# A change to a kernel

A Trainium2 kernel in Tile. Each change is traced through the code before it is run; then its result is given, and at the end why.

## The inputs

From the reference program:

~~~python
D_MODEL = 1024
BATCH = 1
SEQ = 512
DEPTH = 2
GRID_W = 64
CTX_LEN = 256
EPS = 1e-6
NEG_INF = -1e30
MIX_WIDTH = D_MODEL
A_GROUPS = 4
A_CHUNK = 128
A_WIDTH = MIX_WIDTH // 2
A_GDIM = A_WIDTH // A_GROUPS
B_HEADS = 8
B_WIDTH = MIX_WIDTH - A_WIDTH
B_HDIM = B_WIDTH // B_HEADS
NA_ROWS = 8
NA_COLS = 16
NA_QCB = NA_COLS
NA_KCB = 2 * NA_COLS
C_HEADS = 16
C_KV_HEADS = 4
C_HDIM = D_MODEL // C_HEADS
C_QBLOCK = 128
ROPE_THETA = 10000.0
D_FF = 2816
CONV_W = 3
N_EVEN = (DEPTH + 1) // 2
N_ODD = DEPTH // 2
IN_AB = 2 * A_WIDTH + 3 * B_WIDTH
IN_C = (C_HEADS + 2 * C_KV_HEADS) * C_HDIM
HEAD_DIM = 64
MLA_HEADS = 6
MLA_NOPE = 64
MLA_ROPE = 32
MLA_V = 64
MLA_QK = MLA_NOPE + MLA_ROPE
Q_LORA = 256
KV_LORA = 128
SWA_HEADS = 6
SWA_KV_HEADS = 2
SWA_GROUP = SWA_HEADS // SWA_KV_HEADS
WINDOW = 128
SB_HEADS = 4
BLOCK = 128
NUM_BUCKETS = 32
MAX_DISTANCE = 128
MLA_WIDTH = MLA_HEADS * MLA_V
SWA_WIDTH = SWA_HEADS * HEAD_DIM
SB_WIDTH = SB_HEADS * HEAD_DIM
def setup_inputs(seed=0):
    out = dict(first_inputs(seed))
    for name, value in second_inputs(seed + 1).items():
        if name != "x":
            out[name + "_2"] = value
    return out
def setup_inputs(seed=0):
    import zlib
    import numpy as np
    out = dict(_drawn_inputs(seed))
    spreads = {}
    factors = {'a_b_s': 2.946,
     'a_v_g': 5.291,
     'b_rpb': 5.953,
     'c_q_g': 8.0,
     'c_k_g': 8.0,
     'conv_b': 5.393,
     'q_a_norm_2': 8.0,
     'mla_q_norm_2': 8.0,
     'mla_k_norm_2': 8.0,
     'swa_q_norm_2': 7.894,
     'swa_k_norm_2': 8.0,
     'sinks_2': 200.0,
     'rel_bias_2': 2.862}
    for name, (base, spread) in spreads.items():
        noise = np.random.default_rng([zlib.crc32(name.encode()), seed]).standard_normal(out[name].shape)
        drawn = base * np.exp(spread * noise) if base else spread * noise
        out[name] = __import__('jax').numpy.asarray(drawn.astype(out[name].dtype))
    for name, factor in factors.items():
        out[name] = (out[name] * factor).astype(out[name].dtype)
    return out
~~~

## The kernel

This version passes the check below. Parts that the changes do not touch are left out, as marked.

~~~python
import heapq
from contextlib import ExitStack
import numpy as np
import concourse.bass as bass
import concourse.tile as tile
from concourse import mybir
from concourse._compat import with_exitstack
F32 = mybir.dt.float32
F32R = mybir.dt.float32r
I32 = mybir.dt.int32
AF = mybir.ActivationFunctionType
ALU = mybir.AluOpType
# ... lines 13 to 63 left out
def _consts():
# ... lines 65 to 75 left out
    inv = (np.float32(10000.0) ** (-np.arange(16, dtype=np.float32) / np.float32(16))).astype(np.float32)
# ... lines 77 to 85 left out
def weave(main, fill, r=1.0):
    acc = 0.0
    live = True
    for d in main:
        acc += r * d
        while live and acc > 0.0:
            c = next(fill, None)
            live = c is not None
            acc -= c or 0.0
    for _ in fill:
        pass
def chain(*gens):
    for g in gens:
        yield from g
def alternate(*gens):
    live = list(gens)
    while live:
        live = [g for g in live if next(g, live) is not live]
def staged(items, cost=0.5):
    depth = max(len(i) for i in items)
    for s in range(len(items) + depth - 1):
        for i in range(s, s - depth, -1):
            if 0 <= i < len(items) and s - i < len(items[i]):
                items[i][s - i]()
        yield cost
LAG = {
    ("tensor", "tensor"): 0.0, ("tensor", "vector"): 200.0, ("tensor", "scalar"): 200.0, ("vector", "tensor"): 205.0,
    ("vector", "vector"): 128.0, ("vector", "scalar"): 130.0, ("scalar", "tensor"): 230.0, ("scalar", "vector"): 142.0,
    ("scalar", "scalar"): 145.0,
}
TABLES = {"Exp": "e", "Tanh": "et", "Silu": "st", "Sigmoid": "gt", "Sin": "s"}
class _Tile:
    __slots__ = ("tag", "shape", "dtype", "name", "real", "writes", "reads", "ops", "left", "alloc", "slot", "end", "flat")
    def __init__(self, tag, shape, dtype, name, flat=False):
        self.tag, self.shape, self.dtype, self.name, self.flat = tag, shape, dtype, name, flat
        self.real = None
        self.writes, self.reads, self.ops = [], [], []
        self.alloc, self.slot, self.end = False, None, 0.0
class _View:
    __slots__ = ("t", "ap", "steps")
    def __init__(self, t, ap, steps=()):
        self.t, self.ap, self.steps = t, ap, steps
    def _to(self, f):
        return _View(self.t, f(self.ap), self.steps + (f,))
    def __getitem__(self, k):
        return self._to(lambda a: a[k])
    def rearrange(self, s, **kw):
        return self._to(lambda a: a.rearrange(s, **kw))
    def bitcast(self, d):
        return self._to(lambda a: a.bitcast(d))
    def unsqueeze(self, i):
        return self._to(lambda a: a.unsqueeze(i))
    def to_broadcast(self, s):
        return self._to(lambda a: a.to_broadcast(s))
    @property
    def shape(self):
        return self.ap.shape
    @property
    def dtype(self):
        return self.ap.dtype
    def real(self):
        a = self.t.real
        for f in self.steps:
            a = f(a)
        return a
    def box(self):
        if self.t.flat:
            return 0, 1, 0, 1 << 40
        w = 1
        for n in self.t.shape[1:]:
            w *= n
        p0, c0 = divmod(self.ap.offset, w)
        dims = self.ap.ap
        lo = hi = c0
        for s, n in dims[1:]:
            if s < 0:
                lo += s * (n - 1)
            else:
                hi += s * (n - 1)
        return p0, p0 + (dims[0][1] if dims[0][0] else 1), lo, hi + 1
    def free(self):
        n = 1
        for _, c in self.ap.ap[1:]:
# ... lines 169 to 175 stand in the diff
    def __getattr__(self, name):
        return lambda *a, **k: self.s.add(self.eng, name, a, k)
class _Program:
    ENG = ("tensor", "vector", "scalar", "sync", "gpsimd")
    def __init__(self, tc):
        self.tc = tc
        self.ops = []
# ... lines 183 to 188 stand in the diff
        for e in self.ENG:
            setattr(self, e, _Engine(self, e))
    def tag(self, tag, cap, space=None):
        self.caps[tag] = cap
        self.spaces[tag] = space
    def tile(self, tag, shape, dtype, name):
        if tag not in self.caps:
            self.tag(tag, 1)
        key = tuple(shape), dtype
        if key not in self.shapes:
            self.shapes[key] = self.scratch.dram_tensor(f"v{len(self.shapes)}", list(shape), dtype).ap()
# ... lines 200 to 210 stand in the diff
            outs.append(ins.pop())
# ... lines 212 to 218 stand in the diff
                continue
            t = v.t
            if self.spaces[t.tag] == "psum":
                psum = True
                b = (0, 128, 0, 1 << 40)
# ... lines 224 to 234 stand in the diff
        inside = lambda x: p0 <= x[1] and x[2] <= p1 and c0 <= x[3] and x[4] <= c1
        for x in t.writes:
            if x[0] is not o and hit(x) and not (w and t.flat):
                o.pre[x[0].i] = x[0]
        if w:
            for x in t.reads:
                if x[0] is not o and hit(x):
                    o.pre[x[0].i] = x[0]
            if not t.flat:
                t.writes = [x for x in t.writes if not inside(x)]
            t.reads = [x for x in t.reads if not inside(x)]
# ... lines 246 to 283 stand in the diff
    def tails(self):
        tail = [0.0] * len(self.ops)
        for o in reversed(self.ops):
            dma = o.eng in ("sync", "gpsimd")
            tail[o.i] = o.cost + (o.lag + 1200.0 if dma else 0.0) + max(
                (tail[q.i] + self.lag(o.eng, q.eng) for q in o.post), default=0.0)
        return tail
    def order(self, prio=None, window=6000):
        ops = self.ops
        N = len(ops)
        for o in ops:
            o.n, o.ready, o.prio = len(o.pre), 0.0, o.i if prio is None else prio[o.i]
        live = {t: np.zeros(N + 2, np.int32) for t in self.caps}
        slots = {t: [(0.0, i) for i in range(n)] for t, n in self.caps.items()}
        for t in self.made:
            t.alloc, t.end = False, 0.0
            if t.ops:
                t.left = [o.i for o in t.ops]
                live[t.tag][t.left[0]:t.left[-1] + 1] += 1
        for t, a in live.items():
            assert a.max() <= self.caps[t], (t, int(a.max()), int(a.argmax()))
        done = bytearray(N + 1)
        free = {e: 0.0 for e in self.ENG}
        pend = {e: [] for e in self.ENG}
        avail = {e: [] for e in self.ENG}
        parked = {t: [] for t in self.caps}
        far = []
        first = 0
        dma = 0.0
        table = None
        push, pop = heapq.heappush, heapq.heappop
        def enter(o):
            if o.i > first + window:
                push(far, o.i)
            else:
                push(pend[o.eng], (o.ready, o.prio, o.i))
        for o in ops:
            if o.n == 0:
                enter(o)
        out = []
        while len(out) < N:
            best = None
            for e in self.ENG:
                if avail[e]:
                    t = free[e]
                elif pend[e]:
                    t = max(free[e], pend[e][0][0])
                else:
                    continue
                if best is None or t < best[0]:
# ... lines 334 to 339 stand in the diff
                push(av, (x[1], x[2]))
            if not av:
                continue
            o = ops[pop(av)[1]]
            ok = True
            for x in o.tiles:
                if x.alloc:
                    continue
                a = x.left[0]
                if a > first and live[x.tag][first:a].max() >= self.caps[x.tag]:
                    parked[x.tag].append(o)
                    ok = False
                    break
                s = slots[x.tag]
                if s[0][0] > t:
                    push(pe, (s[0][0], o.prio, o.i))
                    ok = False
                    break
            if not ok:
                continue
            for x in o.tiles:
                if not x.alloc:
                    x.alloc = True
                    x.slot = pop(slots[x.tag])[1]
                    a = x.left[0]
                    if a > first:
                        live[x.tag][first:a] += 1
            cost = o.cost
            if o.table is not None and (table is None or table not in o.table):
                cost += 1300.0
                table = o.table[0]
            o.start = t
            free[e] = o.end = t + cost
            if e in ("sync", "gpsimd"):
                dma = max(o.end + 1100.0, dma) + o.lag
                o.end = dma
            out.append(o)
            done[o.i] = 1
            for x in o.tiles:
                x.end = max(x.end, o.end)
                l = x.left
                if len(l) == 1:
                    l.pop()
                    live[x.tag][first:o.i + 1] -= 1
                    push(slots[x.tag], (x.end + 250.0, x.slot))
                else:
                    b = l[-1]
                    l.remove(o.i)
                    if b != o.i:
                        continue
                    live[x.tag][l[-1] + 1:b + 1] -= 1
                if parked[x.tag]:
                    for q in parked[x.tag]:
                        push(avail[q.eng], (q.prio, q.i))
                    parked[x.tag] = []
            for q in o.post:
                q.ready = max(q.ready, o.end + self.lag(e, q.eng))
                q.n -= 1
                if q.n == 0:
                    enter(q)
            if o.i == first:
                while done[first]:
                    first += 1
                while far and far[0] <= first + window:
                    q = ops[pop(far)]
                    push(pend[q.eng], (q.ready, q.prio, q.i))
                for tg in parked:
                    for q in parked[tg]:
                        push(avail[q.eng], (q.prio, q.i))
                    parked[tg] = []
        self.out = out
        return max(o.end for o in out)
    def schedule(self):
        for o in self.ops:
            for p in o.pre.values():
                p.post.append(o)
        return self.order()
    def emit(self, ctx):
        tc = self.tc
        sb = ctx.enter_context(tc.tile_pool(name="sb", bufs=1))
        ps = ctx.enter_context(tc.tile_pool(name="ps", bufs=1, space=PSUM))
        dr = ctx.enter_context(tc.tile_pool(name="dr", bufs=1, space=bass.MemoryType.DRAM))
        pool = {None: sb, "psum": ps, "dram": dr}
        real = lambda v: v.real() if isinstance(v, _View) else v
        ctx.enter_context(tc.manual_schedule())
        for o in sorted(self.out, key=lambda o: (o.start, o.i)):
# ... lines 426 to 432 stand in the diff
        self.specs = []
        self.st = {}
        self.hl = {}
        self.nl = 0
        self.ns = 0
        self.i = 0
    def add(self, key, ap, n, cols=256, g=False):
        self.specs.append((key, ap, n, cols, g))
    def load_to(self, i):
        while self.nl < min(i, len(self.specs)):
            _, ap, n, _, _ = self.specs[self.nl]
            t = self.s.tc.tile("ws", [P, 2048], F32, "ws")
            self.s.nc.sync.dma_start(t[:, :n], ap)
            self.st[self.nl] = t
            self.nl += 1
    def phases(self, i):
        self.load_to(i + 1)
        assert i == self.ns
        self.ns += 1
        nc = self.s.nc
        _, _, n, cols, gen = self.specs[i]
        t = self.st.pop(i)
        if gen:
            return self.phases_g(i, t, n, cols)
        hi = self.s.tc.tile("wh", [P, 2048], F32R, "wh")
        lo = self.s.tc.tile("wl", [P, 2048], F32R, "wl")
        v = lambda a: a[:, :n].rearrange("p (k c) -> p k c", c=cols)
        w = cols // 2
        self.hl[i] = [[v(x)[:, k] for k in range(n // cols)] for x in (hi, lo)]
        def h(j):
            sl = slice(j * w, (j + 1) * w)
            nc.scalar.activation(v(hi)[:, :, sl], v(t)[:, :, sl], AF.Copy)
        def l(j):
            sl = slice(j * w, (j + 1) * w)
            nc.vector.tensor_tensor(v(lo)[:, :, sl], v(t)[:, :, sl], v(hi)[:, :, sl].bitcast(F32), ALU.subtract)
        def last():
            l(1)
            self.load_to(i + 3)
        return [lambda: h(0), lambda: (h(1), l(0)), last]
    def phases_g(self, i, t, n, cols):
        s = self.s
        parts = [s.hl("wg") for _ in range(n // 512)]
        m = 512 // cols
        self.hl[i] = [[parts[k // m][x][:, (k % m) * cols:(k % m + 1) * cols] for k in range(n // cols)] for x in (0, 1)]
        out = []
        for j, (h, l) in enumerate(parts):
            src = t[:, j * 512:(j + 1) * 512]
            out.append(lambda h=h, l=l, src=src: s.split(h, l, src))
        out.append(lambda: self.load_to(i + 3))
        return out
    def split_to(self, i):
        while self.ns < min(i, len(self.specs)):
            for f in self.phases(self.ns):
                f()
    def get(self, key, ahead=True):
        i = self.i
        self.i += 1
        assert self.specs[i][0] == key, (self.specs[i][0], key)
        self.split_to(i + 1)
        if ahead:
            self.load_to(i + 3)
            self.split_to(i + 2)
        return self.hl.pop(i)
    def ahead(self):
        self.split_to(self.i + 2)
    def ahead_phases(self):
        i = self.i + 1
        return self.phases(i) if i == self.ns and i < len(self.specs) else []
class _K:
    def __init__(self, tc, I, out, dbg):
        self.tc = tc
        self.nc = tc
        self.I = I
        self.out = out
        self.dbg = dbg or {}
        self.bg = []
        self.bgq = []
        self.carry = 0.0
        for t, n in (("g", NG), ("ld", NLD), ("X", 8), ("ws", 2), ("wh", 2), ("wl", 2), ("s8", 40), ("s32", 14), ("s64", 2)):
            tc.tag(t, n)
        tc.tag("b", 8, "psum")
        tc.tag("ybd", 1, "dram")
        tc.tag("t5d", 1, "dram")
        self.W = _Weights(self)
    def mm(self, name="mm"):
        return self.tc.tile("b", [P, 512], F32, name)
    def mm2(self, name="U"):
        return [self.mm(name) for _ in range(2)]
    def g(self, name, dtype=F32):
        return self.tc.tile("g", [P, 512], dtype, name)
    def ld(self, name, dtype=F32):
        return self.tc.tile("ld", [P, 512], dtype, name)
    def small(self, n, name, dtype=F32):
        w = 8 if n <= 8 else 32 if n <= 32 else 64
        return self.tc.tile(f"s{w}", [P, w], dtype, name)[:, :n]
    def const(self, shape, name):
        return self.tc.tile(name, shape, F32, name)
    def vec(self, n, a=0, w=None):
        o, ww = VEC[n]
        return self.vecs[:, o + a:o + a + (w or ww - a)]
    def row(self, n, a=0, w=None):
        o, ww = ROW[n]
        return self.rows[:, o + a:o + a + (w or ww - a)]
    def con(self, n, a=0, w=None):
        o, ww = CON[n]
        return self.cons[:, o + a:o + a + (w or ww - a)]
    def dump(self, name, ap, idx=None):
        if name in self.dbg:
            d = self.dbg[name]
            d = d if idx is None else d[idx]
            if ap.dtype != F32:
                ap = ap.bitcast(F32)
            self.nc.sync.dma_start(d, ap)
    def run_bg(self, budget):
        self.carry += budget
        while self.bg and self.carry > 0:
            while len(self.bgq) < 3 and len(self.bgq) < len(self.bg):
                f = self.bg[len(self.bgq)][0]
                self.bgq.append(f() if f else None)
            _, fn, cost = self.bg.pop(0)
            a = self.bgq.pop(0)
            fn(a) if a is not None else fn()
            self.carry -= cost
        if not self.bg:
# ... lines 557 to 565 stand in the diff
        a = self.small(n, "ra")
        b = self.small(n, "rb")
        out.append(y)
        nc.vector.tensor_scalar(a.bitcast(I32), v.bitcast(I32), 1, None, ALU.logical_shift_right)
        yield 0.1
        nc.vector.tensor_scalar(y.bitcast(I32), a.bitcast(I32), -1.0, 1597463007.0, ALU.mult, ALU.add)
        yield 0.1
        for _ in range(3):
            nc.vector.tensor_tensor(a, y, y, ALU.mult)
            yield 0.1
            nc.vector.scalar_tensor_tensor(b, a, -0.5, v, ALU.mult, ALU.mult)
            yield 0.1
            nc.vector.scalar_tensor_tensor(y, b, 1.5, y, ALU.add, ALU.mult)
            yield 0.1
    def rsqrt(self, v, n):
        out = []
        self.run(self.g_rsqrt(v, n, out))
        return out[0]
    def stat_p(self, acc):
        nt = acc.shape[-1] // P
        p = self.mm("st")
        for t in range(nt):
            self.nc.tensor.matmul(p[:, 2 * t:2 * t + 2], acc[:, t * P:(t + 1) * P], self.con("one"), start=True, stop=True)
        return p[:, :2 * nt]
    def g_stat(self, p, n, out):
        nt = p.shape[-1] // 2
        v = self.small(4, "rv")[:, :nt]
        self.nc.vector.tensor_scalar(
            v, p.rearrange("p (t u) -> p t u", u=2)[:, :, 0], 1.0 / n, EPS, ALU.mult, ALU.add)
        yield 0.1
        yield from self.g_rsqrt(v, nt, out)
    def stat_b(self, r):
        nt = r.shape[-1]
        p = self.mm("rb")
        for t in range(nt):
            self.nc.tensor.transpose(p[:, t * P:(t + 1) * P], r[:, t:t + 1].to_broadcast([P, P]), self.con("ident"))
        return p[:, :nt * P]
    def g_row(self, acc, n):
        p = self.stat_p(acc)
        yield 1.2
        out = []
        for i, _ in enumerate(self.g_stat(p, n, out)):
            if i % 6 == 5:
                yield 1.2
        rb = self.stat_b(out[0])
        yield 1.2
        row = self.g("row")[:, :acc.shape[-1]]
        self.nc.scalar.activation(row, rb, AF.Copy)
        yield 0.2
        return row
    def sq_acc(self, acc, x, first):
        nc = self.nc
        if first:
            nc.scalar.activation(acc, x, AF.Square)
        else:
            n = x.shape[-1]
            q = self.g("sq")[:, :n]
            nc.scalar.activation(q, x, AF.Square)
            nc.vector.tensor_tensor(acc, acc, q, ALU.add)
    def apply_items(self, X, rb, A, B, his, los, sl):
        nc = self.nc
        n = sl.stop - sl.start
        def item(k):
            u = []
            def a():
                u.append(self.g("u")[:, :n])
                nc.vector.scalar_tensor_tensor(u[0], X[k][:, sl], A[:, k:k + 1], rb, ALU.mult, ALU.mult)
                nc.scalar.activation(his[k][:, sl], u[0], AF.Identity, bias=B[:, k:k + 1])
            def b():
                nc.vector.scalar_tensor_tensor(
                    los[k][:, sl], u[0], B[:, k:k + 1], his[k][:, sl].bitcast(F32), ALU.add, ALU.subtract)
            return [a, b]
        return [item(k) for k in range(KT)]
    def update_items(self, X, o, rb, G, acc2, sl):
        nc = self.nc
        n = sl.stop - sl.start
        def item(k):
            q, u = [], []
            def z():
                u.append(self.g("u")[:, :n])
# ... lines 646 to 677 left out
    def boundary(self, tail, X, acc, A, B, his, los, first=None, upd=None, fill=None, early=0, rate=0.6):
# ... lines 679 to 703 left out
        def more(c):
            while fill is not None and c > 0:
                d = next(fill, None)
                if d is None:
# ... lines 708 to 719 left out
        if upd is None:
# ... lines 721 to 764 left out
        for _ in range(KT):
# ... lines 766 to 768 left out
        if fill is not None:
# ... lines 770 to 778 left out
    def mod_tasks(self, key, rows, outs, bias, blocks):
# ... lines 780 to 785 left out
        def comp(t, b):
            for i, (c, o) in enumerate(zip(rows, outs)):
                a = self.small(2, "mda")
                for j in range(2):
                    dst = t[j] if i == len(outs) - 1 else self.g("wmj")
                    nc.vector.scalar_tensor_tensor(
                        dst, t[j], 1.0, c[j], ALU.mult, ALU.mult, accum_out=a[:, j:j + 1])
# ... lines 793 to 822 left out
    def times(self, name, a, b):
        t = self.const([P, KT], name)
        if isinstance(b, float):
# ... lines 826 to 829 left out
    def g_lazy(self, gen):
# ... lines 831 to 838 left out
        while True:
            flush()
            g = next(gen, None)
            if g is None:
# ... lines 843 to 848 left out
    def g_proj_f(self, key, streams, post, step=1.2, k0=0):
        hi, lo = self.W.get(key)
        nc = hi[0].shape[1] // P
        def gen():
            for c in range(nc):
                cs = slice(c * P, (c + 1) * P)
                for si, (xh, xl, n) in enumerate(streams):
                    p = self.mm()[:, :n]
                    nk = len(xh)
                    cost = 0.0
                    for k in range(nk):
                        self.mm3(p, hi[k][:, cs], lo[k][:, cs], xh[k], xl[k], k == 0, k == nk - 1)
                        cost += 3 * n / 2400
                        if cost >= step and k < nk - 1:
                            yield cost, ()
                            cost = 0.0
                    phs = [post(c, si, p)]
                    if c == nc - 1 and si == len(streams) - 1:
                        phs.append(self.W.ahead_phases())
                    yield cost, phs
        yield from self.g_lazy(gen())
    def g_proj_t(self, key, streams, post, step=1.2):
        hi, lo = self.W.get(key)
        n = hi[0].shape[1]
        def gen():
            for si, (xh, xl, nt) in enumerate(streams):
                for t in range(nt // P):
# ... lines 876 to 878 left out
                    cost = 0.0
                    for k in range(nk):
                        self.mm3(p, xh[k][:, ts], xl[k][:, ts], hi[k], lo[k], k == 0, k == nk - 1)
                        cost += 3 * n / 2400
                        if cost >= step and k < nk - 1:
                            yield cost, ()
                            cost = 0.0
                    phs = [post(si, t, p)]
                    if t == nt // P - 1 and si == len(streams) - 1:
                        phs.append(self.W.ahead_phases())
                    yield cost, phs
# ... lines 890 to 926 left out
    def layer0(self):
# ... lines 928 to 970 left out
        def g_qk(box):
# ... lines 972 to 987 left out
            def post(c, si, p):
                ph = []
                for h in range(2):
                    if c == 0:
                        ph.append(qpost(h, si, p))
                    elif si == 0:
# ... lines 994 to 997 left out
            yield from self.g_proj_f("in0", st, post)
# ... lines 999 to 1038 left out
        def g_u(u):
            def post(c, si, p):
                us[2 * u + c, si] = self.g("u2")[:, :p.shape[-1]]
                return self.gelu2(us[2 * u + c, si], p)
            yield from self.g_proj_f("in0", st, post)
# ... lines 1044 to 1156 left out
    def g_pipe(self, n, qk, soft, norm, tp, evac, pv, ticks=None):
        stages = ((qk, 0), (tp, 2), (evac, 2), (soft, 0), (norm, 1), (pv, 3))
        for step in range(n + 3):
            for s, lag in stages:
                if s is soft:
                    for f in (ticks or {}).pop(step, ()):
                        f()
                i = step - lag
# ... lines 1165 to 1169 left out
    def g_attn0(self, pr, Q, K, Kl, Qc, Kc, Klc, vl, vc, yd, yc):
# ... lines 1171 to 1180 left out
        items = [("c", h) for h in range(2)] + [(n, h) for n in range(4) for h in range(2)]
# ... lines 1182 to 1203 left out
        def soft(i):
# ... lines 1205 to 1207 left out
            if n == "c":
# ... lines 1209 to 1211 left out
                for t in range(2):
                    ts = slice(t * 256, (t + 1) * 256)
                    nc.scalar.activation(E[:, ts], S[:, ts], AF.Exp, bias=m[:, t:t + 1], accum_out=l[:, t:t + 1])
# ... lines 1215 to 1219 left out
            nc.vector.tensor_scalar(E[:, 256:], S[:, 256:], 1.0, m[:, 0:1], ALU.mult, ALU.max, accum_out=m[:, 1:2])
# ... lines 1221 to 1223 left out
            nc.scalar.activation(E, E, AF.Exp, bias=nm, accum_out=l)
# ... lines 1225 to 1319 left out
    def heads(self, key, n, xh, xl):
        ws, ps = [], []
        def f(h):
            if h == 0:
                for _ in range(n):
                    ws.append(self.W.get(key, False))
# ... lines 1326 to 1338 left out
    def g_ffn(self, kup, kdn, xh, xl, n, post_up, post_dn, bg, first=(), ups=UPS_AHEAD, tail=0):
# ... lines 1340 to 1342 left out
        for pi, (i0, ni) in enumerate(PIECES):
            for i in ups[pi]:
                if i < len(first):
                    ps = first[i]
                else:
                    w = W.get(kup)
# ... lines 1349 to 1352 left out
                last = i == NH - 1 or (ups is UPS_PLAIN and i == ups[pi][-1])
# ... lines 1354 to 1360 left out
                for f in seq:
                    if f is not None:
# ... lines 1363 to 1374 left out
    def tail_units(self, key, n, hh, hl, k0, post):
        out = [[], []]
        for _ in range(n):
            hi, lo = self.W.get(key, False)
            for c in range(hi[0].shape[1] // P):
                cs = slice(c * P, (c + 1) * P)
                for h in range(2):
                    out[h].append(self.tail_group(hi, lo, hh, hl, cs, slice(256 * h, 256 * h + 256), k0, post))
                k0 += 1
        return out
    def tail_group(self, hi, lo, hh, hl, cs, sl, kt, post):
# ... lines 1386 to 1391 left out
        return m, lambda: [f() for f in post(kt, ps[0], sl)]
# ... lines 1393 to 1416 left out
    def layer1(self, sx, sc, tail):
        nc, I, W = self.nc, self.I, self.W
        xh, xl, _ = sx
        ch, cl, _ = sc
# ... lines 1421 to 1425 left out
        for nm in ("c_q_g", "c_k_g"):
            t = self.g("rt" + nm)
            tv = t.rearrange("p (a t f) -> p a t f", a=4, t=4)
            for a, (half, tb) in enumerate(((0, cos), (1, sin), (0, sin), (1, cos))):
                gb = self.row(nm, half * 32, 32).unsqueeze(1).to_broadcast([P, 4, 32])
                nc.vector.tensor_tensor(tv[:, a], tb, gb, ALU.mult)
            tabs.append(tv)
        def g_normrope(xs, nb, tab, outs):
            ss = self.small(16, "hss")[:, :8 * nb]
            raws = []
            hi, lo = W.get("qkv")
# ... lines 1437 to 1467 left out
            def item(j):
# ... lines 1469 to 1488 left out
                return [n, plain] if tab is None else [n, lambda: turn(0), lambda: turn(1)]
            yield from staged([item(j) for j in range(nb)], 0.4)
        V = [self.g("V") for _ in range(3)]
        def vpost(t0):
            def post(si, t, p):
                tt = t0 + t
                return [lambda: nc.scalar.activation(V[tt // 2][:, (tt % 2) * 256:(tt % 2 + 1) * 256], p, AF.Copy)]
            return post
# ... lines 1497 to 1543 left out
        items = [(pair, t, h) for pair in range(8) for t in range(4) for h in range(2)]
# ... lines 1545 to 1576 left out
        def soft(i):
# ... lines 1578 to 1586 left out
            for h in range(2):
# ... lines 1588 to 1590 left out
                nc.scalar.activation(E, st[i - 1 + h][0], AF.Exp, bias=m[:, h:h + 1], accum_out=l[:, 0:1])
                nc.scalar.activation(e, C[:, h * TC:(h + 1) * TC], AF.Exp, bias=m[:, h:h + 1], accum_out=l[:, 1:2])
# ... lines 1593 to 1833 left out
    def mixer2(self, l, tail, acc, A):
# ... lines 1835 to 1873 left out
        def g_lat():
            ss = self.small(8, "lss")
            cq = [self.g("cq") for _ in TT]
            def post(si, t, p):
                def a():
                    q = self.g("sq")
                    nc.scalar.activation(cq[t][:, :256], p, AF.Copy)
                    nc.scalar.activation(q[:, :256], p, AF.Square, accum_out=ss[:, t:t + 1])
                return [a]
            yield from self.g_proj_t(in2, sx, post)
            def post(si, t, p):
                def a():
# ... lines 1886 to 1888 left out
                    nc.scalar.activation(q[:, :128], p[:, :128], AF.Square, accum_out=ss[:, 4 + t:5 + t])
                return [a]
            yield from self.g_proj_t(in2, sx, post)
# ... lines 1892 to 1919 left out
        def g_swin():
# ... lines 1921 to 1924 left out
            for j, (c0, n) in enumerate(((0, 192), (192, 192), (384, 256))):
                def post(si, t, p, j=j, c0=c0, n=n):
# ... lines 1927 to 1939 left out
                yield from self.g_proj_t(in2, sx, post)
# ... lines 1941 to 2033 left out
        for i, nm in enumerate(("mla_q", "mla_k")):
            tv = t_[:, i * 256:(i + 1) * 256].rearrange("p (a t f) -> p a t f", a=4, t=4)
            for a, (half, tb) in enumerate(((0, cos), (1, sin), (0, sin), (1, cos))):
                gb = self.row(nm, l * 32 + half * 16, 16).unsqueeze(1).to_broadcast([P, 4, 16])
# ... lines 2038 to 2159 left out
    def g_attn_mla(self, box, need, tri, O, SC):
        nc = self.nc
        items = [(pr, t, h) for pr in range(3) for t in range(4) for h in range(2)]
# ... lines 2163 to 2171 left out
        def soft(i):
# ... lines 2173 to 2180 left out
            nc.scalar.activation(E[:, :n], E[:, :n], AF.Exp, bias=nm, scale=SC, accum_out=l)
# ... lines 2182 to 2211 left out
    def g_attn_swa(self, l, Q, K, Kl, V, O):
# ... lines 2213 to 2216 left out
        items = [(t, pr) for t in range(4) for pr in range(3)]
# ... lines 2218 to 2239 left out
        def soft(i):
# ... lines 2241 to 2255 left out
            for hh in range(2):
                cs = slice(hh * 256 + 256 - n, hh * 256 + 256)
                nc.scalar.activation(E[:, cs], E[:, cs], AF.Exp, bias=nm[:, hh:hh + 1], accum_out=ll[:, hh:hh + 1])
# ... lines 2259 to 2305 left out
        items = [(pr, t, h) for pr in range(2) for t in range(4) for h in range(2)]
# ... lines 2307 to 2354 left out
    def add(key, name, idx, cols=256, g=0):
        a = I[name]
        for n, u in enumerate(idx):
            W.add(key, a[u], a.shape[2], cols, n < g)
# ... lines 2359 to 2373 left out
        for i, (_, n) in enumerate(SB2_UNITS):
# ... lines 2375 to 2495 left out
def kernel(**inputs):
# ... lines 2497 to 2501 left out
    for n, v in d.items():
        arrays[f"in_{n}"] = v
        I[n] = nc.dram_tensor(f"in_{n}", v.shape, mybir.dt.from_np(v.dtype), kind="ExternalInput").ap()
# ... lines 2505 to 2509 left out
~~~

## The check

Each version is built for the chip and then run in the instruction-level simulator with its race detector on. The run must end, and the outputs must be finite and agree with the reference within bounds. A version can fail by a data race, a semaphore race, a deadlock, NaN or inf, wrong values, a read of memory that it has not written, or a refusal by the build. The simulator fills memory that was never written with NaN and refuses most reads of bytes that still belong to an earlier tile. Tile gives a tile its slot at its first write; tiles of one tag take their slots in the order in which the code first writes them, while other ready work may be reordered; a deadlock over slots is found when the kernel is built.

## Change 1, to the kernel above

~~~diff
--- before.py
+++ after.py
@@ -169,7 +169,7 @@
             n *= c
         return n
 class _Op:
-    __slots__ = ("i", "eng", "name", "args", "kw", "pre", "post", "tiles", "cost", "lag", "table", "prio", "n", "ready", "start", "end")
+    __slots__ = ("i", "eng", "calls", "pre", "post", "tiles", "cost", "lag", "table", "prio", "n", "ready", "start", "end")
 class _Engine:
     def __init__(self, s, eng):
         self.s, self.eng = s, eng
@@ -183,6 +183,7 @@
         self.caps = {}
         self.spaces = {}
         self.made = []
+        self.glued = self.half = None
         import concourse.bacc as bacc
         self.scratch = bacc.Bacc("TRN2", target_bir_lowering=False, num_devices=1)
         self.shapes = {}
@@ -200,11 +201,25 @@
         t = _Tile(tag, tuple(shape), dtype, name, self.spaces[tag] == "dram")
         self.made.append(t)
         return _View(t, self.shapes[key])
+    def glue(self):
+        self.glued = _Op()
+        o = self.glued
+        o.calls, o.pre, o.post, o.tiles, o.cost, o.table = [], {}, [], [], 0.0, None
+    def loose(self):
+        self.glued = None
     def add(self, eng, name, args, kw):
-        o = _Op()
-        o.i, o.eng, o.name, o.args, o.kw = len(self.ops), eng, name, args, kw
-        o.pre, o.post, o.tiles = {}, [], []
-        self.ops.append(o)
+        o = self.glued
+        half = args[0].t if name == "matmul" and args[1].free() == 64 else None
+        if half is not None and half is self.half and len(self.ops[-1].calls) < 4:
+            o = self.ops[-1]
+        self.half = half
+        if o is None or (o.calls and o.eng != eng):
+            o = _Op()
+            o.calls, o.pre, o.post, o.tiles, o.cost, o.table = [], {}, [], [], 0.0, None
+        if not o.calls:
+            o.i, o.eng = len(self.ops), eng
+            self.ops.append(o)
+        o.calls.append((name, args, kw))
         outs = [args[0]]
         ins = list(args[1:])
         if name == "tensor_tensor_reduce":
@@ -212,7 +227,6 @@
         if kw.get("accum_out") is not None:
             outs.append(kw["accum_out"])
         ins += [v for k, v in kw.items() if k != "accum_out"]
-        seen = set()
         psum = False
         for v, w in [(v, False) for v in ins] + [(v, True) for v in outs]:
             if not isinstance(v, _View):
@@ -224,11 +238,10 @@
             else:
                 b = v.box()
             self.touch(o, t, b, w)
-            if t not in seen:
-                seen.add(t)
+            if t not in o.tiles:
                 o.tiles.append(t)
                 t.ops.append(o)
-        self.price(o, psum)
+        self.price(o, name, args, kw, psum)
     def touch(self, o, t, b, w):
         p0, p1, c0, c1 = b
         hit = lambda x: x[1] < p1 and p0 < x[2] and x[3] < c1 and c0 < x[4]
@@ -246,38 +259,37 @@
             t.writes.append((o, *b))
         else:
             t.reads.append((o, *b))
-    def price(self, o, psum):
-        n = o.args[0].free() if isinstance(o.args[0], _View) else 0
-        o.table = None
+    def price(self, o, name, args, kw, psum):
+        views = [v for v in args if isinstance(v, _View)]
+        n = max(v.free() for v in views) if views else 0
         if o.eng == "tensor":
-            if o.name == "transpose":
-                o.cost = 107.0
+            a, b = args[1], args[2]
+            f = a.dtype == F32
+            if name == "transpose":
+                o.cost += 109.0
+            elif f and a.free() == 64:
+                o.cost += b.free() * 1.05
+            elif f:
+                o.cost += max(b.free() / 0.6, 160.0 if b.free() < 16 else 216.0)
             else:
-                a = o.args[1]
-                k = a.ap.ap[0][1]
-                f = o.args[2].dtype == F32
-                n = o.args[2].free()
-                o.cost = n / 2.4 * (4 if f else 1)
-                if f and a.free() == 64:
-                    o.cost /= 2
-                o.cost = max(o.cost, 213.0 if f and a.free() == 128 else 50.0)
+                o.cost += max(b.free() / 2.4, 107.0) + 2.5
         elif o.eng == "scalar":
-            n = max(n, o.args[1].free())
-            o.cost = n * 0.833 + (50 if self.spaces[o.args[1].t.tag] == "psum" else 93)
-            if o.kw.get("accum_out") is not None:
+            o.cost += n * 0.833 + (50 if self.spaces[args[1].t.tag] == "psum" else 93)
+            if kw.get("accum_out") is not None:
                 o.cost += 186
-            f = o.args[2].name if hasattr(o.args[2], "name") else str(o.args[2])
+            f = args[2].name if hasattr(args[2], "name") else str(args[2])
             o.table = TABLES.get(f)
         elif o.eng == "vector":
-            n = max([n] + [v.free() for v in o.args[1:] if isinstance(v, _View)])
-            two = o.name in ("tensor_scalar", "tensor_copy", "memset")
-            ptr = o.name in ("tensor_scalar", "scalar_tensor_tensor") and any(isinstance(v, _View) for v in o.args[2:4][:1 if o.name != "tensor_scalar" else 2])
-            o.cost = n * (0.52 if two and not psum and o.kw.get("accum_out") is None else 1.0417) + 69 + (61 if ptr else 0)
+            fast = name in ("tensor_scalar", "tensor_copy", "memset") and not psum and kw.get("accum_out") is None
+            scal = args[2:4] if name == "tensor_scalar" else args[2:3] if name == "scalar_tensor_tensor" else ()
+            o.cost += n * (0.52 if fast else 1.0417) + 69 + (61 if any(isinstance(v, _View) for v in scal) else 0)
         else:
-            a = o.args[1] if isinstance(o.args[1], _View) else o.args[0]
-            by = a.free() * a.ap.ap[0][1] * 4 if isinstance(a, _View) else 0
+            v = views[0]
             o.cost = 60.0 if o.eng == "sync" else 1030.0
-            o.lag = by / 360.0
+            k = 1
+            for _, c in v.ap.ap:
+                k *= c
+            o.lag = k / 90.0
     @staticmethod
     def lag(p, q):
         return LAG.get((p, q), 910.0 if p in ("sync", "gpsimd") else 220.0)
@@ -334,6 +346,7 @@
                     best = t, e
             assert best is not None, "stuck"
             t, e = best
+            free[e] = t
             pe, av = pend[e], avail[e]
             while pe and pe[0][0] <= t:
                 x = pop(pe)
@@ -426,7 +439,8 @@
             for x in o.tiles:
                 if x.real is None:
                     x.real = pool[self.spaces[x.tag]].tile(list(x.shape), x.dtype, tag=f"{x.tag}{x.slot}", name=x.name)
-            getattr(getattr(tc.nc, o.eng), o.name)(*[real(v) for v in o.args], **{k: real(v) for k, v in o.kw.items()})
+            for name, args, kw in o.calls:
+                getattr(getattr(tc.nc, o.eng), name)(*[real(v) for v in args], **{k: real(v) for k, v in kw.items()})
 class _Weights:
     def __init__(self, s):
         self.s = s
@@ -557,9 +571,11 @@
             self.carry = 0.0
     def mm3(self, out, ahi, alo, bhi, blo, start, stop):
         nc = self.nc
+        nc.glue()
         nc.tensor.matmul(out, ahi, bhi, start=start, stop=False)
         nc.tensor.matmul(out, ahi, blo, start=False, stop=False)
         nc.tensor.matmul(out, alo, bhi, start=False, stop=stop)
+        nc.loose()
     def g_rsqrt(self, v, n, out):
         nc = self.nc
         y = self.small(n, "ry")
~~~

### Trace

1. The hunks, in order.
 - `_Op.__slots__`: `name`, `args` and `kw` give way to `calls`.
 - `_Program.__init__`: adds `glued` and `half`, both None.
 - `glue`, `loose` and `add`: several calls can share one op.
 - `seen` becomes a test on `o.tiles`; `price` takes the call's own arguments.
 - `price`: new cost formulas, accumulated per op. No memory is touched.
 - `order`: `free[e] = t` after an engine is picked.
 - `emit`: loops over `o.calls`.
 - `mm3`: its three matmuls are bracketed by `glue`/`loose`.
 No tag, capacity, shape or index of a buffer changes. The "b" PSUM tag is touched only through grouping and order.

2. `add` for a 128-column stationary operand. `nc.glue()` creates an op with empty `calls`. Call 1: `args[1].free()` is 128, so `half` is None and `o = self.glued`; `if not o.calls` gives it `i` and `eng` and appends it. Calls 2 and 3 find `o.calls` non-empty and `o.eng == eng`, so they join it. `loose()` clears it. `o.calls and o.eng != eng` short-circuits while `eng` is unset, so the empty slot is not read. Result: one op with three matmuls in the written order, `start` on the first call and `stop` on the last as passed.

3. `add` for 64 columns on one output tile, if several `mm3` with such an operand came in a row.
 - First `mm3`: call 1 opens op1; calls 2 and 3 match `half is self.half` with lengths 1 and 2, so op1 has 3.
 - Second: a fresh glued op exists, but call 1 sees length 3 < 4 and joins op1 (4). Call 2 sees 4, takes `self.glued` and opens op2; call 3 joins it (2).
 - Third: calls 1 and 2 bring op2 to 4; call 3 opens op3 (1).
 - Fourth: all three calls join op3 (4), and its glued op stays empty.
 Is that empty op a hole in `self.ops`? It is never appended, and `loose` drops it. No index gap, no lost call.

4. Can `self.ops[-1]` be the wrong op? `self.half = half` is rewritten on every `add`, and any DMA, vector op or other matmul makes it None or another tile. A match therefore means the immediately preceding call was a matmul to this very tile, and that call either appended its op or joined the last one. The merged op is a tensor op. This closes on `self.half = half`.

5. Can merging create a dependency cycle? `touch` adds `x[0]` to `o.pre` only when `x[0] is not o`. All calls of a group are consecutive in program order, so every other op recorded in `writes` or `reads` was appended before the group. Every predecessor has a smaller `i`. A fourth call that pulls in operands of the next K tile makes the group wait for them too, but their producers are also earlier. No cycle arises.

6. Tile lists and slots. `if t not in o.tiles` compares by identity, as `_Tile` defines no equality, so `t.ops` lists each op once. That matters for `t.left`, where `l.remove(o.i)` takes one entry. Could grouping raise the live count above the asserted caps? A group only reads its operands and writes one PSUM tile, so the only tile that can begin at the group is that output, and no other "b" tile is read by a matmul. Operand tiles end at the same group or sooner in compressed numbering. Lifetimes that did not overlap still do not, so `assert a.max() <= self.caps[t]` sees no new maximum.

7. `price` and unset slots. `glue` does not set `lag`; is it read? `tails` uses `o.lag` only for `dma`, and `order` only for `e in ("sync", "gpsimd")`; those ops go through the last branch, which sets it. `cost` starts at 0.0 and `table` at None on both creation paths. For tensor calls `args[1]` and `args[2]` exist: `mm3` passes three positional operands, and `transpose` in `stat_b` passes output, input and identity. Scalar calls read `args[2]` as the older code did.

8. `v = views[0]` in the DMA branch raises an IndexError if a DMA has no `_View`, where the old line fell back to 0 bytes. Does one exist? The weight load writes `t[:, :n]`, and `dump` reads a tile view or sends one out. The "dram" tags go through `tile`, so they are views as well. A direct DRAM-to-DRAM copy does not appear in the printed lines; the remaining DMA sites are left out. No printed line triggers it. For a float32 tensor, elements / 90 equals bytes / 360, so the old rate is kept.

9. `free[e] = t`. Does it break the time order on which `emit` sorts? `t` is either `free[e]` or `max(free[e], pend...)`, so `free` never falls. Take an op that becomes ready at 500 on an engine with free 300: it moves to `avail` at t = 500 and is then parked. When woken it goes straight to `avail`, where `t = free[e]`. Under the old line that could be 300, before its ready time; now it is at least 500. An op pushed back for a slot re-enters `pend` at `s[0][0] > t`, so no endless loop at one time. The change tightens order: a dependent starts at or after `o.end + lag`, and each op's cost is positive, so every producer has a smaller `start`.

10. Slot reuse after reordering. A slot is pushed with `x.end + 250.0`, and a new tile may take it only when `s[0][0] <= t`. All accessors of the old tile therefore have smaller `start` and are emitted before the first write under the same `f"{x.tag}{x.slot}"`. `x.real` is created for every tile of the op before the loop over `o.calls`, so each call of a group finds its tile. The semaphores come from Tile, per emitted instruction. No stale read or cyclic wait follows.

11. "stuck" or a slot deadlock? An op with `a == first` skips the parking test. Finished ops clear `parked[x.tag]`, and advancing `first` clears all of them. A group occupies one index and completes as a whole, so `while done[first]` still advances.

12. PSUM. `add` widens every PSUM box to the whole bank, so writers and readers of one tile stay serial in the model. Grouping keeps matmuls in the order written and only removes foreign matmuls from between them. The Trainium skill's PSUM page says `first_mm` clears the written bits of the bank in the quadrants it touches, so interleaving two groups in one quadrant would be the danger; calls to one tile keep program order, hence flags act as before. The same page warns of row tiles writing one bank together. Can a 64-column group do so? `free() == 64` fixes only how many columns of the array the stationary operand takes; the row position comes from operands in lines left out. Grouping changes neither their order nor their bank.

13. `emit` passes `real(v)` for positional and keyword values per call, so views resolve as before. `o.name`, `o.args` and `o.kw` have no remaining use in the printed lines.

14. Weighing. No certain fault appears. The riskiest new access is the fourth matmul merged into a group; it closes on `half is self.half and len(self.ops[-1].calls) < 4`, which admits only adjacent writes of one tile. Residual risks are an unseen DMA without views and the unseen row positions under a new schedule. The forecast is that the version passes.

Verdict before the run: it passes the check (chance of passing: 90 in 100).

### Result

The version passed the check.

## Why change 1 passed

A near version read memory that it had not written, or went out of bounds:

~~~text
RuntimeError: Attempt to read data for sbuf tensor wl_11422 (id: 1834) accessed memory that's potentially conflicting with
  - wl_11055 (line 440, id: 1762)
~~~

From that version to this one:

~~~diff
--- before.py
+++ after.py
@@ -347,4 +347,5 @@
             assert best is not None, "stuck"
             t, e = best
+            free[e] = t
             pe, av = pend[e], avail[e]
             while pe and pe[0][0] <= t:
~~~

The easiest place to break is the start time in `order`. `t = max(free[e], pend[e][0][0])` moves ready ops into `avail`. If the popped op is parked, or pushed back for a slot, the engine runs nothing, so without `free[e] = t` its clock stays early. The next pass takes `t = free[e]` for whatever remains or returns to `avail`, and `o.start = t` can precede the op's own `o.ready`. `emit` sorts by `(o.start, o.i)`, so a reader can be emitted ahead of its writer.

With `free[e] = t`, an op leaves `pend` only at a `t` not below its ready time, and `free` never goes back; every producer, having positive cost, then has a smaller start.

The near version differs by that line alone. Its message is a read of `wl_11422` while `wl_11055` may still hold the bytes. The slot test `s[0][0] > t` stands in both versions and orders the allocating op behind the old tile; so, likely, a matmul reading `wl_11422` was dated before the vector subtract that writes it. The message does not name the instruction pair. The kernel before the change lacks the line too and passed; no printed rule protected it, so likely its schedule never met the case. The rule comes from the code.

The trace in hindsight. Step 9 decided it: it found the parked op that could restart at 300 although ready at 500, and closed it with `free[e] = t`; step 10 carried that to slots. Step 14 ranked the merged fourth matmul as riskiest, while the near run failed on step 9's line.

Step 11 is false in "Finished ops clear `parked[x.tag]`": when other uses remain and the op is not the tile's latest, `if b != o.i: continue` skips the clearing. The advance of `first` still clears every tag.

Steps 8 and 12 left DMA sites and row positions on left-out lines. The pass settles that the build met no DMA without views, and that the simulator raised no bank fault; it settles nothing about the chip.

To carry over. In a list scheduler whose emission is sorted by computed start, check that an op that is parked or put back cannot later get a start before its own ready time, especially when prices or grouping change the schedule.
